# Transformer layer with attention, windowed pooling, squared-ReLU feed-forward and gated embedding

A Trainium2 kernel in Tile, and a series of changes to it. Each change is traced through the code, then its result is given.

The kernel keeps close to float32 accuracy by splitting most matmul operands into a rounded high part and a remainder (`split`) and multiplying with three matmuls per product (`mm3`). Attention and pooling results become `mix` tiles for the output projection; the feed-forward part forms seven block products `p1` to `p7`, four of whose token operands, `t1` to `t4`, are built from `xval` tiles by `x_sum` and split by `x_high` and `x_low`. SBUF tiles share slots by tag, among them eight `X`, fourteen `K` and six `ra`, and PSUM tags hold two banks each. Tile adds the semaphores from the order of reads and writes, and a slot passes on when every access to its tile is done. Inside `tc.manual_schedule(engines=ALL)` all five engines keep the order of the code.

## The inputs

The reference program's inputs, by name, type and shape:

~~~text
x: float32 [1, 1024, 1024]
p: float32 [1, 1, 1024, 256]
emb_ln_g: float32 [1024]
emb_ln_b: float32 [1024]
w_in: float32 [1, 1024, 2048]
attn_out_g: float32 [1, 512]
w_pool: float32 [1, 4, 128, 128]
pool_scale: float32 [1, 512]
w_out: float32 [1, 1024, 1024]
ln1_g: float32 [1, 1024]
ln1_b: float32 [1, 1024]
w_up: float32 [1, 1024, 4096]
w_down: float32 [1, 4096, 1024]
ln2_g: float32 [1, 1024]
ln2_b: float32 [1, 1024]
w_ple: float32 [1, 256, 1024]
w_ple_gate: float32 [1, 1024, 1024]
ln3_g: float32 [1, 1024]
ln3_b: float32 [1, 1024]
~~~

## The kernel

This version passes the check below. Parts that the changes do not touch are left out, as marked.

~~~python
from contextlib import ExitStack
import concourse.bass as bass
import concourse.tile as tile
from concourse import mybir
from concourse.masks import make_identity
from concourse._compat import with_exitstack
F32 = mybir.dt.float32
F32R = mybir.dt.float32r
AF = mybir.ActivationFunctionType
ALU = mybir.AluOpType
AX = mybir.AxisListType
PSUM = bass.MemoryType.PSUM
DRAM = bass.MemoryType.DRAM
P = 128
S = 1024
D = 1024
NT = S // P
NK = D // P
CH = 512
NH = 8
HD = 64
FF = 4096
NF = FF // P
WINDOWS = (2, 4, 8, 16)
PAD = 16
ALPHA = float(2 ** 0.25)
LN_EPS = 1e-5
RMS_EPS = 1e-6
@with_exitstack
def hymba_layer(ctx: ExitStack, tc: tile.TileContext, x, p, emb_g, emb_b, w_in, attn_g, w_pool,
# ... lines 31 to 33 left out
    V, A, G, T = nc.vector, nc.scalar, nc.gpsimd, nc.tensor
# ... lines 35 to 37 left out
    const = ctx.enter_context(tc.tile_pool(name="const", bufs=1))
    small = ctx.enter_context(tc.tile_pool(name="small", bufs=4))
    sb = ctx.enter_context(tc.tile_pool(name="sb", bufs=1))
    pspool = ctx.enter_context(tc.tile_pool(name="ps", bufs=1, space=PSUM))
    dram = ctx.enter_context(tc.tile_pool(name="dram", bufs=1, space=DRAM))
    BUFS = {"X": 8, "K": 14, "ra": 6, "at": 4, "VS": 3, "DG": 1, "wr": 2, "wt": 4}
    def slot(tag, name, dt=F32):
        return sb.tile([P, 1024], dt, name=name, tag=tag, bufs=BUFS[tag])
    def big(name):
        return sb.tile([P, 2048], F32R, name=name, tag="X", bufs=BUFS["X"])
    def bank(tag, name="bk"):
        return pspool.tile([P, CH], F32, name=name, tag=tag, bufs=2)
    def split(src, h, l, eng=None):
        A.copy(out=h, in_=src)
        (eng or V).tensor_tensor(out=l, in0=src, in1=h.bitcast(F32), op=ALU.subtract)
    def mm3(ps, lh, ll, rh, rl, start, stop, **kw):
        T.matmul(ps, lhsT=lh, rhs=rh, start=start, stop=False, **kw)
        T.matmul(ps, lhsT=lh, rhs=rl, start=False, stop=False, **kw)
        T.matmul(ps, lhsT=ll, rhs=rh, start=False, stop=stop, **kw)
    def load(dst, src):
        nc.sync.dma_start(out=dst, in_=src)
    def load_split(src, h, l, shape=None, eng=None, raw=None):
        raw = slot("wr", "wraw") if raw is None else raw
        load(raw.rearrange(*shape[:1], **shape[1]) if shape else raw, src)
        split(raw, h, l, eng)
    def load_rows(tag, vec, name):
        t = slot(tag, name)
        load(t, vec.unsqueeze(0).broadcast_to([P, D]))
        return t
    def col_block(w, c0):
        h, l = slot("wt", "wh", F32R), slot("wt", "wl", F32R)
        sh = ("p (k c) -> p k c", dict(c=P))
        load_split(w[:, c0:c0 + P].rearrange("(k p) c -> p k c", p=P), h, l, sh)
        return h.rearrange(sh[0], **sh[1]), l.rearrange(sh[0], **sh[1])
    def norm_stats(src, tag="", st=None):
        if st is None:
            st = small.tile([P, 2, 6], F32, name="st", tag="st" + tag)
            for n in range(2):
                V.bn_stats(out=st[:, n, :], in_=src[:, n * CH:(n + 1) * CH])
        mv = small.tile([P, 2], F32, name="mv", tag="mv" + tag)
        V.bn_aggr(out=mv, in_=st)
        var = small.tile([P, 1], F32, name="var", tag="var" + tag)
        V.tensor_scalar_add(out=var, in0=mv[:, 1:2], scalar1=LN_EPS)
        rs = small.tile([P, 1], F32, name="rs", tag="rs" + tag)
        G.tensor_tensor(out=rs, in0=var, in1=mhalf[:, 0:1], op=ALU.pow)
        return mv, rs
    def norm_apply(src, dst, g, b, stats, done=None):
        mv, rs = stats
        parts = [slice(0, CH), slice(CH, D)] if done else [slice(0, D)]
        for cs in parts:
            V.scalar_tensor_tensor(out=dst[:, cs], in0=src[:, cs], scalar=mv[:, 0:1],
                                   in1=g[:, cs], op0=ALU.subtract, op1=ALU.mult)
        for cs in parts:
            V.scalar_tensor_tensor(out=dst[:, cs], in0=dst[:, cs], scalar=rs, in1=b[:, cs],
                                   op0=ALU.mult, op1=ALU.add)
            if done:
                done(cs)
    def layer_norm(src, dst, g, b, tag="", st=None, done=None):
        norm_apply(src, dst, g, b, norm_stats(src, tag, st), done)
    def transposed(src, tags, k0, n):
        tp = bank(tags, "tp")
        for j in range(n):
            T.transpose(tp[:, j * P:(j + 1) * P], src[:, (k0 + j) * P:(k0 + j + 1) * P], ident)
        return tp[:, 0:n * P].rearrange("p (k t) -> p k t", t=P)
    ident = const.tile([P, P], F32, name="ident")
    make_identity(nc, ident)
    mhalf = const.tile([P, 16], F32, name="mhalf")
    V.memset(mhalf, -0.5)
    rc = const.tile([P, 16], F32, name="rc")
    for i in range(16):
        V.memset(rc[:, i:i + 1], 1.0 / (i + 1))
    hm = const.tile([P, 2], F32, name="hm")
# ... lines 110 to 112 left out
    eps = const.tile([P, 1], F32, name="eps")
    V.memset(eps, RMS_EPS)
    osc = const.tile([P, NK], F32, name="osc")
    xspill = dram.tile([NT, P, D], F32, name="xspill")
    xh = [[big("xh").rearrange("p (k t) -> p k t", t=CH) for _ in range(2)] for _ in range(2)]
    xl = [[big("xl").rearrange("p (k t) -> p k t", t=CH) for _ in range(2)] for _ in range(2)]
    def x_ap(parts, k, c):
        return parts[c][k // 4][:, k % 4, :]
# ... lines 121 to 124 left out
    vspill = dram.tile([NT, P, D], F32, name="vspill")
    mspill = dram.tile([NK, P, S], F32, name="mspill")
    def fetch0(i):
        xt[i] = slot("K", "xt")
        load(xt[i], x[i * P:(i + 1) * P, :])
    def fetch_wv(kk):
        load_split(w_in[kk * 256:(kk + 1) * 256, 1024:1536]
                   .rearrange("(k p) c -> p k c", p=P), *wv[kk],
                   ("p (k c) -> p k c", dict(c=CH)), G if kk else V)
    def norm0(i):
        xn[i] = slot("K", "xn")
        layer_norm(xt[i], xn[i], g0, b0)
        ts = slice(i % 4 * P, (i % 4 + 1) * P)
        for q in range(2):
            tp = transposed(xn[i], "b4", 4 * q, 4)
            split(tp, xh[i // 4][q][:, :, ts], xl[i // 4][q][:, :, ts])
    def values(i):
        ts = slice(i % 4 * P, (i % 4 + 1) * P)
        pv = bank("b0", "pv")
        for k in range(NK):
            wh, wl = wv[k // 2]
            cs = slice(k % 2 * CH, (k % 2 + 1) * CH)
            mm3(pv, x_ap(xh, k, i // 4)[:, ts], x_ap(xl, k, i // 4)[:, ts], wh[:, cs], wl[:, cs],
                k == 0, k == NK - 1)
        vst = slot("ra", "vst", F32R)
        parts = vst.rearrange("p (h w d) -> p h w d", w=2, d=HD)
        split(pv.rearrange("p (h d) -> p h d", d=HD), parts[:, :, 0, :], parts[:, :, 1, :])
        load(vspill[i], vst.bitcast(F32))
    class Stream:
        def __init__(self):
            self.parts, self.names, self.due, self.rate = [], [], 0.0, 0.0
        def add(self, steps, name=None):
            self.parts.append(steps)
            self.names.append(name)
        def run(self, n):
            while n > 0 and self.parts:
                if next(self.parts[0], None) is None:
                    self.parts.pop(0)
                    self.names.pop(0)
                else:
                    n -= 1
        def share(self, amount):
            self.due += amount * self.rate
            self.run(int(self.due))
            self.due -= int(self.due)
        def until(self, name):
            while name in self.names:
                self.run(1)
        def finish(self):
            self.run(1 << 30)
# ... lines 175 to 181 left out
    def fetch(c0):
        if c0 not in loaded:
            loaded[c0] = col_block(w_in, c0)
    def proj_chunk(c0, c, evacuate):
        fetch(c0)
        wh, wl = loaded[c0]
        pq = bank("b0", "pq")
        for k in range(NK):
            mm3(pq, wh[:, k, :], wl[:, k, :], x_ap(xh, k, c), x_ap(xl, k, c),
                k == 0, k == NK - 1)
            if k == 1 and blocks.index(c0) + 1 < len(blocks):
                fetch(blocks[blocks.index(c0) + 1])
            if k == NK - 1:
                evacuate(slice(c * CH, (c + 1) * CH), pq)
            yield True
    def queries_keys(pr):
        t = {}
        def q_out(cs, pq):
            if "qs" not in t:
                t["qs"] = [slot("K", "qs", F32R) for _ in range(2)]
            for j in range(2):
                r, r2, qs = rows[j], rows[1 - j], t["qs"][j]
                A.copy(out=qs[r, cs], in_=pq[r])
                V.tensor_tensor(out=qs[r2, cs], in0=pq[r], in1=qs.bitcast(F32)[r, cs],
                                op=ALU.subtract)
        def k_out(cs, pq):
            if "kl" not in t:
                t["kl"] = [slot("K", "kl", F32R) for _ in range(2)]
                t["kh"] = [slot("K", "kh", F32R) for _ in range(2)]
                for j in range(2):
                    G.memset(t["kl"][j].bitcast(F32)[rows[1 - j], :], 0.0)
            for j in range(2):
                r, kh = rows[j], t["kh"][j]
                hf = kh.bitcast(F32)
                A.copy(out=kh[r, cs], in_=pq[r])
                V.tensor_tensor(out=t["kl"][j][r, cs], in0=pq[r], in1=hf[r, cs], op=ALU.subtract)
                nc.sync.dma_start(out=hf[rows[1 - j], cs], in_=hf[r, cs])
# ... lines 219 to 222 left out
    def head_parts(t, j):
        return t["qs"][j], t["kh"][j], t["kl"][j]
    pspill = dram.tile([NT, P, D], F32, name="pspill")
    def embed_start(half):
        praw = slot("VS", "praw").rearrange("p (i e) -> p i e", e=256)
        load(praw, p[half * CH:(half + 1) * CH, :].rearrange("(i q) e -> q i e", q=P))
        if half == 0:
            for k in range(2):
                pw.append((slot("K", "pwh", F32R), slot("K", "pwl", F32R)))
                load_split(w_ple[k * P:(k + 1) * P, :], *pw[k])
        ph, pl = [slot("K", nm, F32R).rearrange("p (k t) -> p k t", t=CH) for nm in ("ph", "pl")]
        for i in range(4):
            ts = slice(i * P, (i + 1) * P)
            split(transposed(praw[:, i, :], "b6", 0, 2), ph[:, :, ts], pl[:, :, ts])
        pt.append((ph, pl))
    def embed(i):
        ts = slice(i % 4 * P, (i % 4 + 1) * P)
        ph, pl = pt[i // 4]
        pe = slot("wt" if i < 4 else "VS", "pe")
        for c in range(2):
            cs = slice(c * CH, (c + 1) * CH)
            ps = bank("b2", "pe")
            for k in range(2):
                mm3(ps, ph[:, k, ts], pl[:, k, ts], pw[k][0][:, cs], pw[k][1][:, cs],
                    k == 0, k == 1)
            A.copy(out=pe[:, cs], in_=ps)
        embedded[i] = pe
    def leave_embed(i):
        load(pspill[i], embedded[i])
# ... lines 252 to 254 left out
    def leave0(i):
        load(xspill[i], xn[i])
# ... lines 257 to 297 left out
    RATES = (0.37, 0.6)
    AHEAD = 3
    def head_values(pr, j):
        vs, h = slot("VS", "vs", F32R), 2 * pr + j
        load(vs.bitcast(F32).rearrange("p (t d) -> p t d", d=P),
             vspill[:, :, h * P:(h + 1) * P].rearrange("t p d -> p t d"))
        return vs.rearrange("p (t d) -> p t d", d=P)
    class Tile:
        def __init__(self, pr, j, t):
            self.pr, self.j, self.t, self.n = pr, j, t, (t + 1) * P
# ... lines 308 to 346 left out
    def gather(k):
# ... lines 348 to 354 left out
        ob = small.tile([HD, 2 * P], F32, name="ob", bufs=2)
# ... lines 356 to 360 left out
    def rms_square(pr):
        sq[pr] = slot("ra", "sq")
        A.activation(out=sq[pr], in_=oraw[pr], func=AF.Square)
    def rms_stats(pr):
        pm = bank("b6", "pm")[:, 0:2 * NT]
        for i in range(NT):
            T.matmul(pm[:, 2 * i:2 * i + 2], lhsT=sq[pr][:, i * P:(i + 1) * P], rhs=hm,
                     start=True, stop=True)
        rs = small.tile([P, 2 * NT], F32, name="rms", bufs=2)
        A.activation(out=rs, in_=pm, func=AF.Identity, bias=eps)
        G.tensor_tensor(out=rs, in0=rs, in1=mhalf, op=ALU.pow)
        ms[pr] = slot("K", "ms")
        G.tensor_copy(out=ms[pr].rearrange("p (n d) -> p n d", d=HD),
                      in_=rs.unsqueeze(2).broadcast_to([P, 2 * NT, HD]))
    def rms_apply(pr, c):
        cs = slice(c * CH, (c + 1) * CH)
        pb = bank("b6", "pb")
        for i in range(4):
            T.transpose(pb[:, i * P:(i + 1) * P],
                        ms[pr][:, (4 * c + i) * P:(4 * c + i + 1) * P], ident)
        V.scalar_tensor_tensor(out=oraw[pr][:, cs], in0=oraw[pr][:, cs],
                               scalar=osc[:, pr:pr + 1], in1=pb, op0=ALU.mult, op1=ALU.mult)
        if pr < 3 and c:
            load(mspill[pr], oraw[pr])
    pooled = {}
    def pool_steps(g):
        t = {}
        def u_out(cs, pq):
            if not t:
                t["h"], t["l"] = slot("K", "uh", F32R), slot("K", "ul", F32R)
            split(pq, t["h"][:, cs], t["l"][:, cs])
        return [proj_chunk(1536 + g * P, c, u_out) for c in range(2)] + [pool_group(g, t)]
    def pool_group(g, t):
        uh, ul = t["h"], t["l"]
        w = WINDOWS[g]
        wpr = small.tile([P, P], F32, name="wpr", bufs=1)
        load(wpr, w_pool[g])
        wph = small.tile([P, P], F32R, name="wph", bufs=1)
        wpl = small.tile([P, P], F32R, name="wpl", bufs=1)
# ... lines 400 to 416 left out
        e = small.tile([P, 16], F32, name="e", bufs=2)
# ... lines 418 to 432 left out
    with tc.manual_schedule(engines={mybir.EngineType.PE}):
        for n in range(-AHEAD, len(tiles)):
# ... lines 435 to 437 left out
            if n + AHEAD < len(tiles):
                ahead = tiles[min(n + AHEAD + 1, len(tiles) - 1)]
                if ahead.j == 0 and ahead.t % 4 == 0:
                    fill.until((ahead.pr, ahead.t // 4))
                weigh(tiles[n + AHEAD])
# ... lines 443 to 445 left out
            else:
# ... lines 447 to 449 left out
                for f, *args in later.pop(n, ()):
                    f(*args)
                if k.j == 1 and k.t == NT - 1:
                    rms_square(k.pr)
                    later.setdefault(n + 2, []).append((rms_stats, k.pr))
                    later.setdefault(n + 8, []).append((rms_apply, k.pr, 0))
                    later.setdefault(n + 10, []).append((rms_apply, k.pr, 1))
        fill.run(4)
        rms_stats(3)
# ... lines 459 to 462 left out
    NG = NF // 2
    korder = (7, 6, 5, 4, 0, 1, 2, 3)
    def mix(k):
        both = big("mix")
        mixh[k], mixl[k] = both[:, 0:S], both[:, S:2 * S]
        raw = pooled[0] if k == 4 else oraw[3] if k == 3 else None
        if raw is None:
            raw = slot("K", "mraw")
            load(raw, mspill[k])
        split(raw, mixh[k], mixl[k])
    OPS = {"p1": ("a11", "b11"), "p2": ("a12", "b21"), "p3": ("s4", "b22"), "p4": ("a22", "t4"),
           "p5": ("s1", "t1"), "p6": ("s2", "t2"), "p7": ("s3", "t3")}
    L, R = slice(0, CH), slice(CH, S)
    def tt(eng, o, i0, i1, op=ALU.subtract):
        eng.tensor_tensor(out=o, in0=i0, in1=i1, op=op)
    xb = {}
    def x_pair(name):
        xb[name] = [[slot("K", name + w, F32R).rearrange("p (k t) -> p k t", t=CH)
                     for _ in range(2)] for w in "hl"]
    def x_op(name, k):
        h, l = xb[name]
        if name[0] == "t":
            return h[:, k, :], l[:, k, :]
        return h[k // 2][:, k % 2, :], l[k // 2][:, k % 2, :]
    def x_split(name, tp, ts):
        h, l = xb[name]
        for m in range(2):
            split(tp[:, 2 * m:2 * m + 2, :], h[m][:, :, ts], l[m][:, :, ts])
    xval = {}
    tokens = "p (k t) -> p k t"
    def normed(i, tps):
        t = i % 4
        ts = slice(t * P, (t + 1) * P)
        xval[i] = slot("ra" if i < 6 else "K", "xval")
        if i < 4:
            for cs, name, tp in zip((L, R), ("b11", "b21"), tps):
                A.copy(out=xval[i][:, cs].rearrange(tokens, t=P), in_=tp)
                x_split(name, tp, ts)
            return
        x_sum("t1", t, tps)
        x_sum("t2", t, tps)
        if i < 6:
            x_split("b22", tps[1], ts)
    def x_sum(name, t, tps=None, eng=V):
        b11, b21, t1, t2 = [xval[i][:, cs] for i in (t, t + 4) for cs in (L, R)]
        v = lambda u: u.rearrange(tokens, t=P)
        if name == "t1":
            tt(V, v(t1), tps[0], v(b11))
        elif name == "t2":
            tt(V, v(t2), tps[1], v(t1))
        elif name == "t3":
            tt(eng, b11, t2, b11)
        else:
            tt(eng, b21, b21, t2)
    def x_part(name, t):
        if name not in xb:
            xb[name] = [big(name + w).rearrange(tokens, t=CH) for w in "hl"]
        b11, b21, t1, t2 = [xval[i][:, cs] for i in (t, t + 4) for cs in (L, R)]
        ts = slice(t * P, (t + 1) * P)
        val = {"t1": t1, "t2": t2, "t3": b11, "t4": b21}[name].rearrange(tokens, t=P)
        return val, xb[name][0][:, :, ts], xb[name][1][:, :, ts]
    def x_high(name, *ts):
        for t in ts:
            val, h, l = x_part(name, t)
            A.copy(out=h, in_=val)
    def x_low(name, *ts, eng=V):
        for t in ts:
            val, h, l = x_part(name, t)
            tt(eng, l, val, h.bitcast(F32))
    wraw, wop = {}, {}
    def up_load(g, f):
        wraw[g, f] = slot("DG" if f else "wr" if g else "VS", "uraw")
        load(wraw[g, f].rearrange("p (k c) -> p k c", c=P),
             w_up[:, (2 * g + f) * P:(2 * g + f + 1) * P].rearrange("(k p) c -> p k c", p=P))
    def up_high(g, names, val, tag):
        h, l = slot(tag, "uh", F32R), slot(tag, "ul", F32R)
        A.copy(out=h, in_=val)
        for name, cs in zip(names, (L, R)):
            wop[g, name] = h[:, cs], l[:, cs]
        return lambda eng=V: tt(eng, l, val, h.bitcast(F32))
    lows = {}
    def up_first_high(g, tag="at"):
        lows[g, 0] = up_high(g, ("a11", "a12"), wraw[g, 0], tag)
    def up_s21(g):
        r1, r2 = wraw[g, 0], wraw[g, 1]
        s21 = wraw[g, 2] = slot("VS" if g else "wr", "s21")
        tt(V, s21[:, R], r2[:, L], r2[:, R], ALU.add)
        tt(V, s21[:, L], s21[:, R], r1[:, L])
    def up_s21_high(g):
        lows[g, 1] = up_high(g, ("s2", "s1"), wraw[g, 2], "wt")
    def up_s3(g):
        tt(V, wraw[g, 1][:, L], wraw[g, 0][:, L], wraw[g, 1][:, L])
    def up_s3_high(g):
        lows[g, 2] = up_high(g, ("s3", "a22"), wraw[g, 1], "wt")
    def up_s4(g):
        tt(V, wraw[g, 0][:, R], wraw[g, 0][:, R], wraw[g, 2][:, L])
    def up_s4_high(g):
        both = slot("VS", "s4", F32R)
        wop[g, "s4"] = both[:, L], both[:, R]
        val = wraw[g, 0][:, R]
        A.copy(out=both[:, L], in_=val)
        lows[g, 3] = lambda: tt(V, both[:, R], val, both.bitcast(F32)[:, L])
    hspill = dram.tile([NG, P, 7 * CH], F32, name="hspill")
    tspill = dram.tile([NG, P, 4 * CH], F32, name="tspill")
    rspill = dram.tile([NT, P, D], F32, name="rspill")
    dsum = {}
    def down_fetch(g):
        dsum[g] = [slot("K", "draw") for _ in range(2)]
        for f in range(2):
            load(dsum[g][f], w_down[(2 * g + f) * P:(2 * g + f + 1) * P, :])
    def down_sums(g):
        r = dsum[g]
        tt(G, r[0][:, L], r[0][:, R], r[0][:, L])
        tt(G, r[0][:, R], r[1][:, R], r[0][:, R])
        tt(G, r[1][:, R], r[1][:, R], r[0][:, L])
        tt(G, r[1][:, L], r[1][:, L], r[1][:, R])
    def down_out(g):
        for n, (f, cs) in enumerate(((1, R), (0, L), (0, R), (1, L))):
            load(tspill[g, :, n * CH:(n + 1) * CH], dsum[g][f][:, cs])
    hid, ups = {}, {}
    def hidden(g, n):
        if (g, n) not in hid:
            hid[g, n] = slot("ra", "hid%d" % n)
        return hid[g, n]
    def square(o):
        A.activation(out=o, in_=o, func=AF.Square)
    def relu2(o, src=None):
        A.activation(out=o, in_=o if src is None else src, func=AF.Relu)
        square(o)
    def quarter(g, name):
        n, cs = {"a11": (0, L), "a12": (0, R), "s2": (1, L), "s1": (1, R), "s4": (2, L),
                 "s3": (2, R), "a22": (3, L), "a21": (3, R)}[name]
        return hidden(g, n)[:, cs]
    def up(g, name, cols=slice(0, CH)):
        a, b = OPS[name]
        wh, wl = wop[g, a]
        ab = "b4" if g % 2 == 0 else "b0"
        key = {"p5": "B", "p3": "B", "p2": "C"}.get(name, "A")
        first = name in ("p1", "p5", "p2")
        if first and cols.start == 0:
            ups[g, key] = bank("b2" if key == "B" else ab, "pu")
        for k in range(4):
            xh1, xl1 = x_op(b, k)
            ks = slice(k * P, (k + 1) * P)
            mm3(ups[g, key][:, cols], wh[:, ks], wl[:, ks], xh1[:, cols], xl1[:, cols],
                first and k == 0 and cols.start == 0, True,
                skip_group_check=not first or k > 0 or cols.start > 0)
    def keep(g, name):
        A.copy(out=quarter(g, name), in_=ups[g, "A"])
    def take(g, name, key):
        o = quarter(g, name)
        tt(V, o, ups[g, key], o, ALU.add)
    def hidden_sums(g, n):
        q = lambda name: quarter(g, name)
        if n == 0:
            tt(V, q("s1"), q("a21"), q("a22"), ALU.add)
            tt(V, q("s2"), q("s1"), q("a11"))
        else:
            tt(V, q("s4"), q("a12"), q("s2"))
            tt(V, q("s3"), q("a11"), q("a21"))
    def hidden_out(g, n):
        load(hspill[g, :, n * S:min(n * S + S, 7 * CH)],
             hidden(g, n)[:, L] if n == 3 else hidden(g, n))
    g1 = load_rows("VS", ln1_g[0], "g1")
    b1 = load_rows("VS", ln1_b[0], "b1")
    x_pair("b11")
    x_pair("b21")
    xr = {}
    accs = ("b0", "b2", "b4")
    engines = {"V": V, "G": G}
    takes = ("VVVVVVVV", "GVGVGVGV", "GGVGGGVG")
    for i in range(3):
        xr[i] = slot("at", "xr")
        load(xr[i], xspill[i])
    for r0 in range(0, NT, 3):
        tiles = range(r0, min(NT, r0 + 3))
        acc = {(i, c): bank(accs[i - r0], "acc") for i in tiles for c in range(2)}
        if r0 == 3:
            x_pair("b22")
        final = r0 + 3 >= NT
        if final:
            up_load(0, 0)
            up_load(0, 1)
            up_first_high(0)
        wo = {}
        for n, k in enumerate(korder):
            wo[k] = slot("wt", "wh", F32R), slot("wt", "wl", F32R)
            raw = None
            if final and n > 5:
                raw = sb.tile([P, 2048], F32, name="wraw2", tag="X", bufs=BUFS["X"])[:, 0:D]
            load_split(w_out[k * P:(k + 1) * P, :], *wo[k], eng=engines[takes[r0 // 3][n]],
                       raw=raw)
            if r0 == 0:
                mix(k)
            if final and n == NK - 2:
                continue
            for i in tiles:
                for m in (n - 1, n) if final and n == NK - 1 else (n,):
                    km, ts = korder[m], slice(i * P, (i + 1) * P)
                    wh, wl = wo[km]
                    for c in range(2):
                        cs = slice(c * CH, (c + 1) * CH)
                        mm3(acc[i, c], mixh[km][:, ts], mixl[km][:, ts], wh[:, cs], wl[:, cs],
                            m == 0, m == NK - 1)
        if final:
            x_high("t2", 0, 1)
            x_low("t2", 0, 1)
            up_load(1, 0)
            break
        for i in tiles:
            for c in range(2):
                cs = slice(c * CH, (c + 1) * CH)
                V.scalar_tensor_tensor(out=xr[i][:, cs], in0=xr[i][:, cs], scalar=ALPHA,
                                       in1=acc[i, c], op0=ALU.mult, op1=ALU.add)
            layer_norm(xr[i], xr[i], g1, b1)
            tps = [transposed(xr[i], "b6", 4 * q, 4) for q in range(2)]
            normed(i, tps)
            load(rspill[i], xr[i])
            if i + 3 < NT:
                xr[i + 3] = slot("at", "xr")
                load(xr[i + 3], xspill[i + 3])
    NS = NG // 2
    stages = (("p1", "p2"), ("p6", "p5"), ("p3", "p7"), ("p4",))
    raws = (("at", "at"), ("K", "wr"), ("wt", "wt"), ("ra", "at"))
    draw, dop, dlow = {}, {}, {}
    def down_load(s, j, q):
        g = 2 * s + q
        for side in range(2):
            raw = draw[g, j, side] = slot(raws[j][q], "draw%d" % j)
            w1, w2 = [w_down[(2 * g + f) * P:(2 * g + f + 1) * P, :] for f in range(2)]
            if side == 0:
                load(raw[:, 0:CH if j == 3 else S], hspill[g, :, j * S:min(j * S + S, 7 * CH)])
            elif j == 1:
                load(raw, tspill[g, :, 0:2 * CH])
            else:
                t3, t4 = tspill[g, :, 2 * CH:3 * CH], tspill[g, :, 3 * CH:4 * CH]
                for cs, src in zip((L, R), ((w1[:, L], w2[:, L]), None, (w2[:, R], t3),
                                            (t4,))[j]):
                    load(raw[:, cs], src)
    def down_high(s, j, q):
        g = 2 * s + q
        for side in range(2):
# ... lines 705 to 710 left out
            else:
                both = big("dop")
                h, l = both[:, 0:S], both[:, S:2 * S]
            A.copy(out=h, in_=raw)
# ... lines 715 to 720 left out
    def down_low(s, j, q):
        tt(V, *dlow[2 * s + q, j])
    xtags = ["DG", "VS", "VS", "VS", "ra", "ra", "ra", "ra"]
    xres = {}
    def fetch_rows(i):
        xres[i] = slot(xtags[i], f"xres{i}")
        load(xres[i], rspill[i])
    ET = mybir.EngineType
    ALL = {ET.PE, ET.DVE, ET.Activation, ET.Pool, ET.SP}
    started = set()
    def into(r, t, c, src):
        i, cs = 4 * r + t, slice(c * CH, (c + 1) * CH)
        if (i, c) in started:
            V.tensor_tensor(out=xres[i][:, cs], in0=xres[i][:, cs], in1=src, op=ALU.add)
        else:
            started.add((i, c))
            V.scalar_tensor_tensor(out=xres[i][:, cs], in0=xres[i][:, cs], scalar=ALPHA,
                                   in1=src, op0=ALU.mult, op1=ALU.add)
    takers = {"p1": (0, 0), "p6": (0, 1), "p7": (1, 1), "p4": (1, 0), "p5": (1, 1), "p3": (0, 1),
              "p2": (0, 0)}
    sums = {}
    def down(s, name, t):
        a, b = OPS[name]
        ts = slice(t * P, (t + 1) * P)
        first = name in ("p1", "p5", "p2")
        key = "A" if name in ("p1", "p6", "p7", "p4") else "C" if name == "p2" else "B"
        if first:
            sums[t, key] = bank("b0" if key == "C" or key == "B" and t > 1 else
                                "b6" if key == "B" else "b2" if t < 2 else "b4", "pd")
        ps = sums[t, key]
        for q in range(2):
            (ah, al), (bh, bl) = dop[2 * s + q, a], dop[2 * s + q, b]
            mm3(ps, ah[:, ts], al[:, ts], bh, bl, first and q == 0, True,
                skip_group_check=not first or q > 0)
        r, c = takers[name]
        into(r, t, c, ps)
    SEQ = [("p1", t) for t in range(4)]
    SEQ += [(name, t) for t in range(4) for name in ("p2", "p6")]
    SEQ += [(name, t) for name in ("p5", "p3", "p7", "p4") for t in range(4)]
    PLAN = {0: [("h", 0, 2, 0)], 1: [("d", 1, 1, 0)], 2: [("l", 0, 2, 0), ("d", 1, 0, 0)],
            3: [("h", 0, 2, 1), ("d", 1, 1, 1)], 5: [("l", 0, 2, 1)], 7: [("h", 0, 3, 0)],
# ... lines 762 to 767 left out
    FIRST = {6: [("h", 0, 2, 0)], 8: [("l", 0, 2, 0), ("h", 0, 2, 1)], 10: [("l", 0, 2, 1)],
# ... lines 769 to 774 left out
    def beside(s, n):
        plan = (PLAN if s else FIRST).get(n, ())
        for what, nx, j, q in plan:
            if s + nx < NS:
                acts[what](s + nx, j, q)
    with tc.manual_schedule(engines=ALL):
        stats, tps = {}, {}
        def finish_rows(i):
            for c in range(2):
                cs = slice(c * CH, (c + 1) * CH)
                V.scalar_tensor_tensor(out=xr[i][:, cs], in0=xr[i][:, cs], scalar=ALPHA,
                                       in1=acc[i, c], op0=ALU.mult, op1=ALU.add)
            stats[i] = norm_stats(xr[i])
        def b22_parts(i, w):
            ts = slice(i % 4 * P, (i % 4 + 1) * P)
            h, l = xb["b22"]
            for m in range(2):
                src, hm_ = tps[i][1][:, 2 * m:2 * m + 2, :], h[m][:, :, ts]
                if w == 0:
                    A.copy(out=hm_, in_=src)
                else:
                    tt(V, l[m][:, :, ts], src, hm_.bitcast(F32))
        H0, H1 = slice(0, CH // 2), slice(CH // 2, CH)
        up_s21(0)
        lows[0, 0]()
        x_sum("t3", 0, eng=G)
        x_sum("t4", 0, eng=G)
        up_first_high(1, "wt")
        x_high("t1", 0, 1)
        x_high("t3", 0)
        x_high("t4", 0)
        up_s21_high(0)
        finish_rows(6)
        x_low("t3", 0, eng=G)
        x_low("t4", 0, eng=G)
        up(0, "p1")
        lows[1, 0]()
        x_low("t1", 0)
        finish_rows(7)
        lows[0, 1]()
        x_low("t1", 1, eng=G)
        keep(0, "a11")
        up(0, "p2")
        norm_apply(xr[6], xr[6], g1, b1, stats[6])
        up(1, "p1")
        keep(1, "a11")
        take(0, "a11", "C")
        norm_apply(xr[7], xr[7], g1, b1, stats[7])
        up(1, "p2")
        x_sum("t3", 1, eng=G)
        x_sum("t4", 1, eng=G)
        up(0, "p6", H0)
        tps[6] = [transposed(xr[6], "b6", 4 * q, 4) for q in range(2)]
        normed(6, tps[6])
        x_high("t2", 2)
        b22_parts(6, 0)
        up(0, "p5", H0)
        tps[7] = [transposed(xr[7], tag, 4 * q, 4) for q, tag in enumerate(("b2", "b4"))]
        normed(7, tps[7])
        x_high("t2", 3)
        x_low("t2", 2)
        b22_parts(7, 0)
        x_low("t2", 3)
        for t in (2, 3):
            x_sum("t4", t, eng=G)
        x_high("t1", 2, 3)
        b22_parts(7, 1)
        up_s3(0)
        x_low("t1", 2, 3)
        up(0, "p6", H1)
        keep(0, "a21")
        up_s3_high(0)
        x_high("t3", 1)
        x_low("t3", 1, eng=G)
        for t in (2, 3):
            x_sum("t3", t)
        lows[0, 2]()
        x_high("t3", 2, 3)
        x_high("t4", 2, 3)
        x_low("t3", 2, 3)
        x_high("t4", 1)
        up(0, "p5", H1)
        x_low("t4", 1, 2, 3, eng=G)
        take(1, "a11", "C")
        up_s4(0)
        relu2(quarter(0, "a11"))
        b22_parts(6, 1)
        up_s4_high(0)
        lows[0, 3]()
        relu2(quarter(1, "a11"))
        down_fetch(0)
        for i in (6, 7):
            load(rspill[i], xr[i])
        for g in range(NG):
            n1, n2 = g + 1 if g + 1 < NG else None, g + 2 if g + 2 < NG else None
            m = g if g < 4 else g + 1
            if g:
                up(g, "p6")
                keep(g, "a21")
                relu2(quarter(g - 1, "a21"))
                up_s4_high(g)
                lows[g, 2]()
                if n1:
                    lows[n1, 0]()
            if n1:
                up_load(n1, 1)
# ... lines 881 to 885 left out
            if g:
                up(g, "p5")
                lows[g, 3]()
                hidden_sums(g - 1, 0)
                hidden_out(g - 1, 1)
            if n2:
                up_load(n2, 0)
            if not n1:
                down_high(0, 0, 0)
                down_load(0, 1, 1)
            up(g, "p7")
            keep(g, "a22")
            take(g, "a22", "B")
# ... lines 899 to 903 left out
            if m + 1 < NG:
                down_fetch(m + 1)
            if not n1:
                down_low(0, 0, 0)
                relu2(quarter(g, "a22"))
                down_high(0, 0, 1)
            if n1:
                if g:
                    up(n1, "p1")
                    keep(n1, "a11")
                relu2(quarter(g, "a22"))
                up_s21(n1)
                if g:
                    up(n1, "p2")
                    take(n1, "a11", "C")
                up_s21_high(n1)
                if not n2:
                    for q in range(2):
                        down_load(0, 0, q)
            up(g, "p4")
            relu2(quarter(g, "a12"), ups[g, "A"])
            hidden_out(g, 0)
            hidden_out(g, 3)
            if g == 3:
                down_sums(4)
            if n1:
                if g:
                    relu2(quarter(n1, "a11"))
                lows[n1, 1]()
                up_s3(n1)
            else:
                down_low(0, 0, 1)
                down_high(0, 1, 0)
            up(g, "p3")
            take(g, "a21", "B")
            if n1:
# ... lines 940 to 948 left out
            if g == 3:
                down_out(4)
                down_fetch(5)
        for s in range(NS - 1):
            for n, (name, t) in enumerate(SEQ):
                down(s, name, t)
                if s == 0:
                    g = NG - 1
# ... lines 957 to 959 left out
                        down_load(0, 2, 1)
                    if n in (1, 2):
                        hidden_sums(g, n - 1)
                        hidden_out(g, n)
                    if n == 2:
                        for i in range(4, NT):
                            fetch_rows(i)
                    if n == 3:
                        down_load(0, 3, 0)
                        down_load(0, 3, 1)
                beside(s, n)
    gw, graw = [], []
    tags = iter(["at"] * 4 + ["wt"] * 4)
    g2 = load_rows("K", ln2_g[0], "g2")
    b2 = load_rows("K", ln2_b[0], "b2")
    def gate_rest(k):
        h, l = gw[k]
        G.tensor_tensor(out=l, in0=graw[k], in1=h.bitcast(F32), op=ALU.subtract)
    def gate_weights(k):
        if k < 4:
            gw.append((slot(next(tags), "gwh", F32R), slot(next(tags), "gwl", F32R)))
        else:
            both = big("gw")
            gw.append((both[:, 0:D], both[:, D:2 * D]))
        graw.append(slot("ra" if k % 4 < 2 else "wr", "graw"))
        load(graw[k], w_gate[k * P:(k + 1) * P, :])
        A.copy(out=gw[k][0], in_=graw[k])
    for k in range(4):
        gate_weights(k)
        gate_rest(k)
    x2 = {}
    def norm2(i):
        layer_norm(xres[i], xres[i], g2, b2, "2")
    def turn2(i):
        both = big("x2")
        x2[i] = [both[:, w * S:(w + 1) * S].rearrange("p (k t) -> p k t", t=P) for w in range(2)]
        tps = [transposed(xres[i], "b0", 4 * q, 4) for q in range(2)]
        for q, tp in enumerate(tps):
            A.copy(out=x2[i][0][:, 4 * q:4 * q + 4, :], in_=tp)
        return tps
    def rest2(i, tps):
        for q, tp in enumerate(tps):
            ks = slice(4 * q, 4 * q + 4)
            V.tensor_tensor(out=x2[i][1][:, ks, :], in0=tp, in1=x2[i][0].bitcast(F32)[:, ks, :],
                            op=ALU.subtract)
    def gate(i, sg, pe, cs, c, eng):
        (xh2, xl2) = x2[i]
        pg = bank("b6" if c % 2 else "b4", "pg")[:, 0:cs.stop - cs.start]
        for k in range(NK):
            mm3(pg, xh2[:, k, :], xl2[:, k, :], gw[k][0][:, cs], gw[k][1][:, cs],
                k == 0, k == NK - 1)
        A.activation(out=sg[:, cs], in_=pg, func=AF.Sigmoid)
        eng.tensor_tensor(out=sg[:, cs], in0=sg[:, cs], in1=pe[:, cs], op=ALU.mult)
    def merge(i, sg, cs):
        V.scalar_tensor_tensor(out=xres[i][:, cs], in0=xres[i][:, cs], scalar=ALPHA,
                               in1=sg[:, cs], op0=ALU.mult, op1=ALU.add)
    def store(i, cs):
        load(out[i * P:(i + 1) * P, cs], xres[i][:, cs])
    halves = (slice(0, CH), slice(CH, D))
    quarters = [slice(c, c + 256) for c in range(0, D, 256)]
    with tc.manual_schedule(engines={mybir.EngineType.PE, mybir.EngineType.DVE}):
        for n, (name, t) in enumerate(SEQ[:12]):
            down(NS - 1, name, t)
            beside(NS - 1, n)
        for k in range(4, NK):
            gate_weights(k)
        g3 = load_rows("K", ln3_g[0], "g3")
        b3 = load_rows("K", ln3_b[0], "b3")
        with tc.manual_schedule(engines={mybir.EngineType.Pool}):
            gate_rest(4)
            gate_rest(5)
            for name, t in SEQ[12:17]:
                down(NS - 1, name, t)
            norm2(0)
            gate_rest(6)
            for name, t in SEQ[17:24]:
                down(NS - 1, name, t)
            gate_rest(7)
            tps = turn2(0)
            rest2(0, tps)
            for name, t in SEQ[24:26]:
                down(NS - 1, name, t)
            norm2(1)
        for name, t in SEQ[26:]:
            down(NS - 1, name, t)
        for i in range(NT):
            last = i == NT - 1
            sg, pe = slot("K", "sg"), slot("K", "pe")
            load(pe, pspill[i])
            if not last:
                gate(i, sg, pe, halves[0], 0, G)
                tps = turn2(i + 1)
                gate(i, sg, pe, halves[1], 1, G)
            if i:
                layer_norm(xres[i - 1], xres[i - 1], g3, b3)
                store(i - 1, slice(0, D))
            if not last:
                rest2(i + 1, tps)
                if i + 2 < NT:
                    norm2(i + 2)
                for cs in halves:
                    merge(i, sg, cs)
        st = small.tile([P, 4, 6], F32, name="st", tag="st4")
        for c, cs in enumerate(quarters):
            gate(i, sg, pe, cs, c, V)
            merge(i, sg, cs)
            V.bn_stats(out=st[:, c, :], in_=xres[i][:, cs])
        layer_norm(xres[i], xres[i], g3, b3, st=st, done=lambda cs: store(i, cs))
_INS = ['x', 'p', 'emb_ln_g', 'emb_ln_b', 'w_in', 'attn_out_g', 'w_pool', 'pool_scale', 'w_out',
        'ln1_g', 'ln1_b', 'w_up', 'w_down', 'ln2_g', 'ln2_b', 'w_ple', 'w_ple_gate',
        'ln3_g', 'ln3_b']
_OUTS = [((1, 1024, 1024), 'float32')]
def kernel(**inputs):
    import numpy as _np
    import concourse.bacc as _bacc
    import concourse.tile as _tile
    from concourse import mybir as _mybir
    from concourse.bass_utils import run_bass_kernel_spmd as _run
    nc = _bacc.Bacc("TRN2", target_bir_lowering=False, num_devices=1)
    arrays, args = {}, []
    for name in _INS:
        a = _np.ascontiguousarray(inputs[name])
        arrays[f"in_{name}_dram"] = a
        args.append(nc.dram_tensor(f"in_{name}_dram", a.shape, _mybir.dt.from_np(a.dtype), kind="ExternalInput").ap())
    for i, (shape, dtype) in enumerate(_OUTS):
        dt = _mybir.dt.from_np(_np.dtype(dtype))
        args.append(nc.dram_tensor(f"out_{i}_dram", shape, dt, kind="ExternalOutput").ap())
    with _tile.TileContext(nc, schedule_with_timeline_sim=True) as tc:
        hymba_layer(tc, *args)
    r = _run(nc, [arrays], core_ids=[0])
    got = tuple(r.results[0][f"out_{i}_dram"] for i in range(len(_OUTS)))
    return got[0]
~~~

## The check

Each version is built for the chip and then run in the instruction-level simulator with its race detector on. The run must end, and the outputs must be finite and agree with the reference within bounds. A version can fail by a data race (a PSUM bank conflict among them), a semaphore race, a deadlock, NaN or inf, wrong values, a read of memory that it has not written, or a refusal by the build. The simulator fills memory that was never written with NaN and refuses most reads of bytes that still belong to an earlier tile. Tile gives a tile its slot at its first write; tiles of one tag take their slots in the order in which the code first writes them, while other ready work may be reordered; a deadlock over slots is found when the kernel is built.

## Change 1, to the kernel above

~~~diff
--- before.py
+++ after.py
@@ -605,8 +605,7 @@
             xh1, xl1 = x_op(b, k)
             ks = slice(k * P, (k + 1) * P)
             mm3(ups[g, key][:, cols], wh[:, ks], wl[:, ks], xh1[:, cols], xl1[:, cols],
-                first and k == 0 and cols.start == 0, True,
-                skip_group_check=not first or k > 0 or cols.start > 0)
+                first and k == 0, True, skip_group_check=not first or k > 0)
     def keep(g, name):
         A.copy(out=quarter(g, name), in_=ups[g, "A"])
     def take(g, name, key):
@@ -644,6 +643,7 @@
             up_load(0, 0)
             up_load(0, 1)
             up_first_high(0)
+            lows[0, 0]()
         wo = {}
         for n, k in enumerate(korder):
             wo[k] = slot("wt", "wh", F32R), slot("wt", "wl", F32R)
@@ -796,23 +796,15 @@
                     tt(V, l[m][:, :, ts], src, hm_.bitcast(F32))
         H0, H1 = slice(0, CH // 2), slice(CH // 2, CH)
         up_s21(0)
-        lows[0, 0]()
-        x_sum("t3", 0, eng=G)
-        x_sum("t4", 0, eng=G)
+        x_high("t1", 0, 1)
         up_first_high(1, "wt")
-        x_high("t1", 0, 1)
-        x_high("t3", 0)
-        x_high("t4", 0)
+        x_low("t1", 0, 1, eng=G)
+        finish_rows(6)
         up_s21_high(0)
-        finish_rows(6)
-        x_low("t3", 0, eng=G)
-        x_low("t4", 0, eng=G)
         up(0, "p1")
-        lows[1, 0]()
-        x_low("t1", 0)
+        lows[0, 1]()
+        lows[1, 0](G)
         finish_rows(7)
-        lows[0, 1]()
-        x_low("t1", 1, eng=G)
         keep(0, "a11")
         up(0, "p2")
         norm_apply(xr[6], xr[6], g1, b1, stats[6])
@@ -821,20 +813,22 @@
         take(0, "a11", "C")
         norm_apply(xr[7], xr[7], g1, b1, stats[7])
         up(1, "p2")
-        x_sum("t3", 1, eng=G)
-        x_sum("t4", 1, eng=G)
+        for t in (0, 1):
+            x_sum("t3", t, eng=G)
+        for t in (0, 1):
+            x_sum("t4", t, eng=G)
+        tps[6] = [transposed(xr[6], "b6", 4 * q, 4) for q in range(2)]
         up(0, "p6", H0)
-        tps[6] = [transposed(xr[6], "b6", 4 * q, 4) for q in range(2)]
         normed(6, tps[6])
         x_high("t2", 2)
         b22_parts(6, 0)
-        up(0, "p5", H0)
         tps[7] = [transposed(xr[7], tag, 4 * q, 4) for q, tag in enumerate(("b2", "b4"))]
         normed(7, tps[7])
         x_high("t2", 3)
         x_low("t2", 2)
         b22_parts(7, 0)
         x_low("t2", 3)
+        up(0, "p5", H0)
         for t in (2, 3):
             x_sum("t4", t, eng=G)
         x_high("t1", 2, 3)
~~~

The change lets any `first` product in `up` start at `k == 0` whatever its columns, and reorders the early splits, sums and transposes, moving `up(0, "p5", H0)` later. Two things are to be checked: whether `ups[0, "B"]` still holds `p5` in both column halves when `p3` accumulates, and whether `xb["t3"]` and `xb["t4"]` are written for token tile 0 before `p7` and `p4` read them.

`up` takes a bank only at `cols.start == 0`, so the `H0` and `H1` calls of `p5` share `ups[0, "B"]`. With `first and k == 0` the `H1` call starts again. The Trainium skill's page "PSUM — Partial Sum Buffer" states that such a matmul clears the written bits of the whole bank in the quadrants it writes, and leaves the data. Columns 0:256 keep `p5` with clear bits, and the first matmul of `p3` overwrites them. This place breaks, but `up(g, "p7")` stands before `up(g, "p3")`.

The sums of tile 0 still run, in the new loops. The splits `x_high("t3", 0)` and `x_high("t4", 0)` and their lows are gone, and the calls left name tiles 1, 2 and 3. In `x_part` these cover columns 128:512 of each `k`. Columns 0:128 of `xb["t3"]` have no writer.

`up(0, "p7")` reads all 512 columns of the high part at `k == 0`. Those bytes lie in an `X` slot and still belong to an earlier tile; `mix` tiles filled all eight. The read is refused, ahead of `p4` and `p3`. A chip would multiply the leftovers.

Verdict: it reads memory that it has not written, or goes out of bounds.

Result: the version read memory that it had not written, or went out of bounds.

~~~text
RuntimeError: Attempt to read data for sbuf tensor t3h_4795 (id: 628) accessed memory that's potentially conflicting with
  - mix_3947 (line 47, id: 501)
~~~

## Change 2, to the kernel above

~~~diff
--- before.py
+++ after.py
@@ -605,8 +605,7 @@
             xh1, xl1 = x_op(b, k)
             ks = slice(k * P, (k + 1) * P)
             mm3(ups[g, key][:, cols], wh[:, ks], wl[:, ks], xh1[:, cols], xl1[:, cols],
-                first and k == 0 and cols.start == 0, True,
-                skip_group_check=not first or k > 0 or cols.start > 0)
+                first and k == 0, True, skip_group_check=not first or k > 0)
     def keep(g, name):
         A.copy(out=quarter(g, name), in_=ups[g, "A"])
     def take(g, name, key):
@@ -644,6 +643,7 @@
             up_load(0, 0)
             up_load(0, 1)
             up_first_high(0)
+            lows[0, 0]()
         wo = {}
         for n, k in enumerate(korder):
             wo[k] = slot("wt", "wh", F32R), slot("wt", "wl", F32R)
@@ -796,23 +796,15 @@
                     tt(V, l[m][:, :, ts], src, hm_.bitcast(F32))
         H0, H1 = slice(0, CH // 2), slice(CH // 2, CH)
         up_s21(0)
-        lows[0, 0]()
-        x_sum("t3", 0, eng=G)
-        x_sum("t4", 0, eng=G)
+        x_high("t1", 0, 1)
         up_first_high(1, "wt")
-        x_high("t1", 0, 1)
-        x_high("t3", 0)
-        x_high("t4", 0)
+        x_low("t1", 0, 1, eng=G)
+        finish_rows(6)
         up_s21_high(0)
-        finish_rows(6)
-        x_low("t3", 0, eng=G)
-        x_low("t4", 0, eng=G)
         up(0, "p1")
-        lows[1, 0]()
-        x_low("t1", 0)
+        lows[0, 1]()
+        lows[1, 0](G)
         finish_rows(7)
-        lows[0, 1]()
-        x_low("t1", 1, eng=G)
         keep(0, "a11")
         up(0, "p2")
         norm_apply(xr[6], xr[6], g1, b1, stats[6])
@@ -835,6 +827,7 @@
         x_low("t2", 2)
         b22_parts(7, 0)
         x_low("t2", 3)
+        up(0, "p5", H0)
         for t in (2, 3):
             x_sum("t4", t, eng=G)
         x_high("t1", 2, 3)
@@ -852,9 +845,9 @@
         x_high("t3", 2, 3)
         x_high("t4", 2, 3)
         x_low("t3", 2, 3)
-        x_high("t4", 1)
+        x_high("t4", 0, 1)
         up(0, "p5", H1)
-        x_low("t4", 1, 2, 3, eng=G)
+        x_low("t4", 0, 1, 2, 3, eng=G)
         take(1, "a11", "C")
         up_s4(0)
         relu2(quarter(0, "a11"))
~~~

The change drops the column test from the start flag in `up`, rearranges the early splits, drops two early sums, adds an `up(0, "p5", H0)` call and splits `t4` of token tile 0 later. Two things are to be checked: whether `xb["t3"]` and `xb["t4"]` receive their summed values for token tile 0, and whether `keep(0, "a21")` can get an `ra` slot while `xval[0]` awaits its last reader.

`x_sum("t3", 0, eng=G)` and `x_sum("t4", 0, eng=G)` are deleted, and the sums left name tile 1 and `for t in (2, 3)`. `x_high("t4", 0, 1)` therefore copies the unsummed right half of `xval[0]`, and no call splits `t3` for tile 0. Both are faults of the run. So is the start flag: the `H1` call of `p5` clears the bank's written bits, and `p3` then overwrites columns 0:256. A slot deadlock is found at the build, before any of these.

`xval[0]` to `xval[5]` fill the six `ra` slots. `xval[4]` and `xval[5]` end with the early `t1` splits and the tile 1 sums, and their slots go to `hidden(0, 0)` and `hidden(1, 0)` at the two `keep` calls for `"a11"`.

`keep(0, "a21")` needs a slot for `hidden(0, 3)`. Held are those two and `xval[0]` to `xval[3]`: six of six. ACT's order is fixed, and `x_high("t4", 0, 1)`, `x_high("t3", 1)`, `x_high("t3", 2, 3)` and both `relu2` calls on `"a11"` stand behind that copy. Each holder needs one of them, so none is released. `up_s3_high(0)` stands there too, so the single `DG` slot also stays taken.

Verdict: it deadlocks.

Result: the version deadlocked.

~~~text
DeadlockException: Deadlock detected!
Tile hid3_4801 (needed by I-4802, InstTensorCopy from kernel.py::610) is waiting for a slot of tag 'ra' of pool 'sb' (bufs=6); all of that tag's slots are held by hid0_4658, hid0_4688, xval_4049, xval_4086, xval_4123, xval_4362.
Tile uraw_4856 (needed by I-4857, InstDMACopy from kernel.py::58) is waiting for a slot of tag 'DG' of pool 'sb' (bufs=1); all of that tag's slots are held by uraw_4446.
If the tiles on a line above must be live at the same time, raise bufs= for their tag or give some of them another tag.
  line 1080, in kernel: with _tile.TileContext(nc, schedule_with_timeline_sim=True) as tc:
~~~

## Change 3, to the kernel above

~~~diff
--- before.py
+++ after.py
@@ -599,14 +599,13 @@
         ab = "b4" if g % 2 == 0 else "b0"
         key = {"p5": "B", "p3": "B", "p2": "C"}.get(name, "A")
         first = name in ("p1", "p5", "p2")
-        if first and cols.start == 0:
+        if first:
             ups[g, key] = bank("b2" if key == "B" else ab, "pu")
         for k in range(4):
             xh1, xl1 = x_op(b, k)
             ks = slice(k * P, (k + 1) * P)
-            mm3(ups[g, key][:, cols], wh[:, ks], wl[:, ks], xh1[:, cols], xl1[:, cols],
-                first and k == 0 and cols.start == 0, True,
-                skip_group_check=not first or k > 0 or cols.start > 0)
+            mm3(ups[g, key], wh[:, ks], wl[:, ks], xh1, xl1, first and k == 0, True,
+                skip_group_check=not first or k > 0)
     def keep(g, name):
         A.copy(out=quarter(g, name), in_=ups[g, "A"])
     def take(g, name, key):
~~~

The change makes `up` ignore `cols`, so each call takes a new bank if `first` and multiplies all columns. Two things are to be checked: whether the `p6` product enters `ups[0, "A"]` exactly once over the `H0` and `H1` calls, and whether all columns of `xb["t2"]` and `xb["t1"]` that the `H0` calls read are written by then.

`p6` is not `first`, so both calls add to the bank that `p1` started, `ups[0, "A"]`. With `cols` ignored each call multiplies all 512 columns, and after the `H1` call columns 0:256 of the bank hold `p1` plus twice `p6`. This place breaks, but only once the second call has run.

Before `up(0, "p6", H0)` the code has `x_high("t2", 0, 1)` and `x_low("t2", 0, 1)`, which write columns 0:256 of each `k`. `x_high("t2", 2)` and `x_high("t2", 3)` stand after the call, and their values come from transposes of `xr[6]` and `xr[7]` that PE also issues after it. Tile makes a read wait for writes earlier in the code, and `manual_schedule` keeps this order.

At `k == 0` the first matmul reads the high part of `xb["t2"]` over columns 0:512. Columns 256:512 have no write yet; their bytes in the `X` slot belong to an earlier tile, one of the `mix` tiles that filled the tag. The read is refused there. `up(0, "p5", H0)` has the same hole in `xb["t1"]`, later on PE. On a chip the leftover products would stay in the sum.

Verdict: it reads memory that it has not written, or goes out of bounds.

Result: the version read memory that it had not written, or went out of bounds.

~~~text
RuntimeError: Attempt to read data for sbuf tensor t2h_4595 (id: 603) accessed memory that's potentially conflicting with
  - mix_3862 (line 47, id: 487)
~~~

## Change 4, to the kernel above

~~~diff
--- before.py
+++ after.py
@@ -821,10 +821,12 @@
         take(0, "a11", "C")
         norm_apply(xr[7], xr[7], g1, b1, stats[7])
         up(1, "p2")
-        x_sum("t3", 1, eng=G)
-        x_sum("t4", 1, eng=G)
+        for t in (0, 1):
+            x_sum("t3", t, eng=G)
+        for t in (0, 1):
+            x_sum("t4", t, eng=G)
+        tps[6] = [transposed(xr[6], "b6", 4 * q, 4) for q in range(2)]
         up(0, "p6", H0)
-        tps[6] = [transposed(xr[6], "b6", 4 * q, 4) for q in range(2)]
         normed(6, tps[6])
         x_high("t2", 2)
         b22_parts(6, 0)
~~~

The change runs `x_sum` for `t3` and `t4` on token tiles 0 and 1 after `up(1, "p2")`, and issues the `xr[6]` transposes before `up(0, "p6", H0)`. Two things are to be checked: whether `xb["t3"]` and `xb["t4"]` hold the intended tile 0 values when `p7` and `p4` read them, and whether `xval[0]` and `xval[4]` free their `ra` slots for the `keep` calls.

The early `x_sum("t3", 0, eng=G)` and `x_sum("t4", 0, eng=G)` remain, and `x_high` and `x_low` then split `xval[0]` into columns 0:128 of `xb["t3"]` and `xb["t4"]`, which are `X` tiles of their own. The new tile 0 sums rewrite only `xval[0]`, and Tile holds them until those splits have read it. The split calls that follow name tiles 1, 2 and 3. So `p7` and `p4` read the first sums.

`xval[0]` to `xval[5]` fill six `ra` slots. Pool runs the early sums and lows, the `pow` of each `finish_rows`, `x_low("t1", 1, eng=G)`, then the four sums. Their inputs come from ACT copies placed before `keep(0, "a11")` and from DVE work up to `finish_rows(7)`, none of which waits for a `keep`. Pool therefore finishes, and `xval[0]`, `xval[4]` and `xval[5]` give three slots to `keep(0, "a11")`, `keep(1, "a11")` and `keep(0, "a21")`.

The moved transposes write `b6` banks, last read by the `normed` call of tile 5 before the block, and wait for `norm_apply(xr[6], xr[6], g1, b1, stats[6])`, which stands before every `take` on DVE, while `p6` adds to the `b4` bank of `ups[0, "A"]`. Neither disturbs the other.

Verdict: it passes the check.

Result: the version passed the check.

## Change 5, on top of change 4

~~~diff
--- before.py
+++ after.py
@@ -605,8 +605,7 @@
             xh1, xl1 = x_op(b, k)
             ks = slice(k * P, (k + 1) * P)
             mm3(ups[g, key][:, cols], wh[:, ks], wl[:, ks], xh1[:, cols], xl1[:, cols],
-                first and k == 0 and cols.start == 0, True,
-                skip_group_check=not first or k > 0 or cols.start > 0)
+                first and k == 0, True, skip_group_check=not first or k > 0)
     def keep(g, name):
         A.copy(out=quarter(g, name), in_=ups[g, "A"])
     def take(g, name, key):
@@ -644,6 +643,7 @@
             up_load(0, 0)
             up_load(0, 1)
             up_first_high(0)
+            lows[0, 0]()
         wo = {}
         for n, k in enumerate(korder):
             wo[k] = slot("wt", "wh", F32R), slot("wt", "wl", F32R)
@@ -796,23 +796,15 @@
                     tt(V, l[m][:, :, ts], src, hm_.bitcast(F32))
         H0, H1 = slice(0, CH // 2), slice(CH // 2, CH)
         up_s21(0)
-        lows[0, 0]()
-        x_sum("t3", 0, eng=G)
-        x_sum("t4", 0, eng=G)
+        x_high("t1", 0, 1)
         up_first_high(1, "wt")
-        x_high("t1", 0, 1)
-        x_high("t3", 0)
-        x_high("t4", 0)
+        x_low("t1", 0, 1, eng=G)
+        finish_rows(6)
         up_s21_high(0)
-        finish_rows(6)
-        x_low("t3", 0, eng=G)
-        x_low("t4", 0, eng=G)
         up(0, "p1")
-        lows[1, 0]()
-        x_low("t1", 0)
+        lows[0, 1]()
+        lows[1, 0](G)
         finish_rows(7)
-        lows[0, 1]()
-        x_low("t1", 1, eng=G)
         keep(0, "a11")
         up(0, "p2")
         norm_apply(xr[6], xr[6], g1, b1, stats[6])
@@ -837,6 +829,7 @@
         x_low("t2", 2)
         b22_parts(7, 0)
         x_low("t2", 3)
+        up(0, "p5", H0)
         for t in (2, 3):
             x_sum("t4", t, eng=G)
         x_high("t1", 2, 3)
@@ -846,17 +839,17 @@
         up(0, "p6", H1)
         keep(0, "a21")
         up_s3_high(0)
-        x_high("t3", 1)
-        x_low("t3", 1, eng=G)
+        x_high("t3", 0, 1)
+        x_low("t3", 0, 1, eng=G)
         for t in (2, 3):
             x_sum("t3", t)
         lows[0, 2]()
         x_high("t3", 2, 3)
         x_high("t4", 2, 3)
         x_low("t3", 2, 3)
-        x_high("t4", 1)
+        x_high("t4", 0, 1)
         up(0, "p5", H1)
-        x_low("t4", 1, 2, 3, eng=G)
+        x_low("t4", 0, 1, 2, 3, eng=G)
         take(1, "a11", "C")
         up_s4(0)
         relu2(quarter(0, "a11"))
~~~

The change removes the column test from the start flag in `up`, moves the tile 0 splits of `t3` and `t4` later, and adds an `up(0, "p5", H0)` call. Two things are to be checked: whether `ups[0, "B"]` keeps `p5` in every column until `p3` has accumulated, and whether `keep(0, "a21")` can get an `ra` slot ahead of the last reads of `xval[0]`.

`up(0, "p5", H0)` now stands twice, after `b22_parts(6, 0)` and after `x_low("t2", 3)`. Each takes a `b2` bank, and the second one is `ups[0, "B"]`. The `H1` call then starts in that same bank at `k == 0`. By the Trainium skill's page "PSUM — Partial Sum Buffer" this clears the written bits of the whole bank, so the first matmul of `p3` replaces `p5` in columns 0:256. That is a wrong sum at run time; a slot deadlock stops the build earlier.

The six `ra` slots hold `xval[0]` to `xval[5]`. Pool's sums for tiles 0 and 1 end the use of `xval[4]` and `xval[5]`, whose slots go to `hidden(0, 0)` and `hidden(1, 0)`.

`xval[0]` is now read by `x_high("t3", 0, 1)` and `x_high("t4", 0, 1)`, both on ACT behind `keep(0, "a21")`. At that `keep` the holders are two hidden tiles and `xval[0]` to `xval[3]`, six of six. `xval[1]` to `xval[3]` wait for later `x_high` calls, and the hidden tiles for `relu2` on `"a11"`, all on ACT behind the same copy. It waits for instructions that wait for it; `up_s3_high(0)`, also behind, keeps the one `DG` slot taken.

Verdict: it deadlocks.

Result: the version deadlocked.

~~~text
DeadlockException: Deadlock detected!
Tile hid3_4803 (needed by I-4804, InstTensorCopy from kernel.py::610) is waiting for a slot of tag 'ra' of pool 'sb' (bufs=6); all of that tag's slots are held by hid0_4658, hid0_4688, xval_4049, xval_4086, xval_4123, xval_4362.
Tile uraw_4860 (needed by I-4861, InstDMACopy from kernel.py::58) is waiting for a slot of tag 'DG' of pool 'sb' (bufs=1); all of that tag's slots are held by uraw_4446.
If the tiles on a line above must be live at the same time, raise bufs= for their tag or give some of them another tag.
  line 1082, in kernel: with _tile.TileContext(nc, schedule_with_timeline_sim=True) as tc:
~~~

## Change 6, to the kernel above

~~~diff
--- before.py
+++ after.py
@@ -844,17 +844,17 @@
         up(0, "p6", H1)
         keep(0, "a21")
         up_s3_high(0)
-        x_high("t3", 1)
-        x_low("t3", 1, eng=G)
+        x_high("t3", 0, 1)
+        x_low("t3", 0, 1, eng=G)
         for t in (2, 3):
             x_sum("t3", t)
         lows[0, 2]()
         x_high("t3", 2, 3)
         x_high("t4", 2, 3)
         x_low("t3", 2, 3)
-        x_high("t4", 1)
+        x_high("t4", 0, 1)
         up(0, "p5", H1)
-        x_low("t4", 1, 2, 3, eng=G)
+        x_low("t4", 0, 1, 2, 3, eng=G)
         take(1, "a11", "C")
         up_s4(0)
         relu2(quarter(0, "a11"))
~~~

The change adds token tile 0 to the later `x_high` and `x_low` calls for `t3` and `t4`, keeping its earlier splits. Two things are to be checked: whether the second split leaves `xb["t3"]` and `xb["t4"]` with the values that `p7` and `p4` need, and whether `keep(0, "a21")` can get an `ra` slot while `xval[0]` still has readers to come.

`xval[0]` is summed once for `t3` and once for `t4`, early, and no printed sum for tile 0 follows. The second `x_high` copies the same values into the same columns 0:128, and the second `x_low` subtracts the same high part. Both stand before the loop that issues `p7` and `p4`, so the operands come out unchanged. This place holds.

`xval[0]` to `xval[5]` take all six `ra` slots. `xval[4]` and `xval[5]` end with the `t1` splits and the sums of tiles 0 and 1; their slots serve `keep(0, "a11")` and `keep(1, "a11")`.

`keep(0, "a21")` then asks for a slot for `hidden(0, 3)`. The holders are `hidden(0, 0)`, `hidden(1, 0)` and `xval[0]` to `xval[3]`, six of six. `xval[0]` now has readers in `x_high("t3", 0, 1)` and `x_high("t4", 0, 1)`, on ACT behind this `keep`. `xval[1]` needs the same calls, `xval[2]` and `xval[3]` need `x_high("t3", 2, 3)`, and the hidden tiles need their `relu2`, all further along ACT's fixed order. The copy waits for a slot that only instructions behind it can free. `up_s3_high(0)` is stuck there too, so `up_load(1, 1)` never gets the one `DG` slot.

Verdict: it deadlocks.

Result: the version deadlocked.

~~~text
DeadlockException: Deadlock detected!
Tile hid3_4798 (needed by I-4799, InstTensorCopy from kernel.py::611) is waiting for a slot of tag 'ra' of pool 'sb' (bufs=6); all of that tag's slots are held by hid0_4668, hid0_4698, xval_4049, xval_4086, xval_4123, xval_4362.
Tile uraw_4851 (needed by I-4852, InstDMACopy from kernel.py::58) is waiting for a slot of tag 'DG' of pool 'sb' (bufs=1); all of that tag's slots are held by uraw_4446.
If the tiles on a line above must be live at the same time, raise bufs= for their tag or give some of them another tag.
  line 1087, in kernel: with _tile.TileContext(nc, schedule_with_timeline_sim=True) as tc:
~~~
